# A change to a kernel

A Trainium2 kernel in Tile. Each change is traced through the code before it is run; then its result is given, and at the end why.

## The inputs

From the reference program:

~~~python
D_MODEL = 1024
BATCH = 1
SEQ = 512
DEPTH = 1
CHUNK = 64
MIX_WIDTH = D_MODEL
CONV_W = MIX_WIDTH // 2
LRU_W = MIX_WIDTH - CONV_W
N_CONV_HEADS = 8
N_LRU_HEADS = 8
CONV_HD = CONV_W // N_CONV_HEADS
LRU_HD = LRU_W // N_LRU_HEADS
SHORT_CONV_K = 3
LRU_CONV_K = 4
LRU_C = 8.0
N_IN = 3 * CONV_W + 2 * LRU_W
PEER_HEADS = 8
PEER_TOPK = 16
N_KEYS = 128
N_EXPERTS = N_KEYS * N_KEYS
PEER_DK = 128
PEER_DK_HALF = PEER_DK // 2
PEER_BLOCK = 128
EPS = 1e-6
kernel_name = "hybrid_conv_rglru_peer_adaln_block"
_drawn_inputs = setup_inputs
def setup_inputs(seed: int = 0) -> dict:
    key = jax.random.key(seed)
    ks = jax.random.split(key, 24)
    f32 = jnp.float32
    L = DEPTH
    def nrm(k, shape, scale):
        return jax.random.normal(k, shape, f32) * scale
    a8 = jax.random.uniform(ks[13], (L, N_LRU_HEADS, LRU_HD), f32, 0.9, 0.999)
    a_base = a8 ** (1.0 / LRU_C)
    lru_lambda = jnp.log(a_base) - jnp.log1p(-a_base)
    return {
        "x": nrm(ks[0], (BATCH, SEQ, D_MODEL), 1.0),
        "c": nrm(ks[1], (BATCH, D_MODEL), 1.0),
        "w_ada": nrm(ks[2], (L, D_MODEL, 6 * D_MODEL), 0.5 * D_MODEL ** -0.5),
        "b_ada": nrm(ks[3], (L, 6 * D_MODEL), 0.02),
        "norm1_g": 1.0 + nrm(ks[4], (L, D_MODEL), 0.02),
        "w_in": nrm(ks[5], (L, D_MODEL, N_IN), D_MODEL ** -0.5),
        "conv_a_w": nrm(ks[6], (L, SHORT_CONV_K, CONV_W), SHORT_CONV_K ** -0.5),
        "conv_b_w": nrm(ks[7], (L, LRU_CONV_K, LRU_W), LRU_CONV_K ** -0.5),
        "conv_b_b": nrm(ks[8], (L, LRU_W), 0.02),
        "w_r": nrm(ks[9], (L, N_LRU_HEADS, LRU_HD, LRU_HD), LRU_HD ** -0.5),
        "b_r": nrm(ks[10], (L, N_LRU_HEADS, LRU_HD), 0.02),
        "w_i": nrm(ks[11], (L, N_LRU_HEADS, LRU_HD, LRU_HD), LRU_HD ** -0.5),
        "b_i": nrm(ks[12], (L, N_LRU_HEADS, LRU_HD), 0.02),
        "lru_lambda": lru_lambda,
        "gn_a": 1.0 + nrm(ks[14], (L, CONV_W), 0.02),
        "gn_b": 1.0 + nrm(ks[15], (L, LRU_W), 0.02),
        "w_out": nrm(ks[16], (L, MIX_WIDTH, D_MODEL), MIX_WIDTH ** -0.5),
        "norm2_g": 1.0 + nrm(ks[17], (L, D_MODEL), 0.02),
        "w_q": nrm(ks[18], (L, D_MODEL, PEER_HEADS * PEER_DK), D_MODEL ** -0.5),
        "sub_keys": nrm(ks[19], (L, PEER_HEADS, 2, N_KEYS, PEER_DK_HALF), PEER_DK_HALF ** -0.5),
        "expert_u": nrm(ks[20], (L, N_EXPERTS, D_MODEL), D_MODEL ** -0.5),
        "expert_v": nrm(ks[21], (L, N_EXPERTS, D_MODEL), PEER_HEADS ** -0.5),
        "final_g": 1.0 + nrm(ks[22], (D_MODEL,), 0.02),
    }
def setup_inputs(seed=0):
    import zlib
    import numpy as np
    out = dict(_drawn_inputs(seed))
    spreads = {}
    factors = {'norm1_g': 5.495,
     'conv_b_b': 3.281,
     'b_r': 53.912,
     'b_i': 48.931,
     'gn_a': 22.112,
     'gn_b': 53.321,
     'norm2_g': 29.417,
     'final_g': 22.299}
    for name, (base, spread) in spreads.items():
        noise = np.random.default_rng([zlib.crc32(name.encode()), seed]).standard_normal(out[name].shape)
        drawn = base * np.exp(spread * noise) if base else spread * noise
        out[name] = __import__('jax').numpy.asarray(drawn.astype(out[name].dtype))
    for name, factor in factors.items():
        out[name] = (out[name] * factor).astype(out[name].dtype)
    return out
~~~

## The kernel

This version passes the check below. Parts that the changes do not touch are left out, as marked.

~~~python
from contextlib import ExitStack
from itertools import chain
import concourse.bass as bass
import concourse.tile as tile
from concourse import mybir
from concourse._compat import with_exitstack
F32 = mybir.dt.float32
FR = mybir.dt.float32r
F16 = mybir.dt.float16
I32 = mybir.dt.int32
U32 = mybir.dt.uint32
AF = mybir.ActivationFunctionType
OP = mybir.AluOpType
AX = mybir.AxisListType
T = 512
D = 1024
KB = 8
NT = 4
NE = 128
EPS = 1e-6
SMALL = {}
_off = 0
# ... lines 23 to 26 left out
NSMALL = _off
@with_exitstack
def block_kernel(ctx, tc, xT, small, w_ada1, w_ada, b_ada, w_in, w_r, w_i, w_out, w_q, keys, uT, u, v, final_g, out):
    nc = tc.nc
    PS = bass.MemoryType.PSUM
    const = ctx.enter_context(tc.tile_pool(name="const", bufs=1))
    persist = ctx.enter_context(tc.tile_pool(name="persist", bufs=1))
    wring = ctx.enter_context(tc.tile_pool(name="wring", bufs=2))
    dram = ctx.enter_context(tc.tile_pool(name="dram", bufs=1, space=bass.MemoryType.DRAM))
    def sm(name, lo=0, n=None):
        o, w = SMALL[name]
        return small_sb[:, o + lo:o + lo + (w if n is None else n)]
    small_sb = const.tile([128, NSMALL], F32, name="small_sb")
    nc.sync.dma_start(small_sb, small)
    ii = const.tile([128, 128], I32, name="ii")
    nc.gpsimd.iota(ii, pattern=[[1, 128]], base=0, channel_multiplier=-1)
    ident = const.tile([128, 128], F32, name="ident")
    nc.vector.tensor_scalar(ident, ii, 0.0, None, op0=OP.is_equal)
    iota = const.tile([128, 128], F32, name="iota")
    nc.gpsimd.iota(iota, pattern=[[1, 128]], base=0, channel_multiplier=0, allow_small_or_imprecise_dtypes=True)
    ones = const.tile([128, 1], F32, name="ones")
    nc.vector.memset(ones, 1.0)
    hind = const.tile([128, 2], F32, name="hind")
# ... lines 50 to 52 left out
    sel2 = const.tile([128, XB], F32, name="sel2")
    nc.vector.tensor_add(sel2, ident[:, 0:XB], ident[:, XB:2 * XB])
    h2 = persist.tile([128, 2, KB, T], FR, name="h2")
    h2h, h2l = h2[:, 0], h2[:, 1]
    def load_w(src):
        raw = wring.tile([128, KB, 128], F32, name="wraw", bufs=WR)
        nc.sync.dma_start(raw, src)
        return raw
    def high(raw):
        hi = wring.tile([128, KB, 128], FR, name="whi", bufs=WB)
        nc.scalar.activation(hi, raw, AF.Copy)
        return hi
    def low(raw, hi):
        lo = wring.tile([128, KB, 128], FR, name="wlo", bufs=WB)
        nc.vector.tensor_sub(lo, raw, hi.bitcast(F32))
        return lo
    def split_w(raw):
        hi = high(raw)
        return hi, low(raw, hi)
    def mm3(ps, hi, lo, xh, xl, ks, first, last):
        for k in ks:
            nc.tensor.matmul(ps, hi[:, k, :], xh(k), start=first and k == ks[0], stop=False)
            nc.tensor.matmul(ps, hi[:, k, :], xl(k), start=False, stop=False)
            nc.tensor.matmul(ps, lo[:, k, :], xh(k), start=False, stop=last and k == ks[-1])
    pro = ExitStack()
    pers2 = pro.enter_context(tc.tile_pool(name="pers2", bufs=1))
    xs = pers2.tile([128, KB, T], F32, name="xs")
    for k in range(0, KB, 2):
        nc.sync.dma_start(xs[:, k:k + 2, :], xT[k * 128:(k + 2) * 128, :].rearrange("(k p) t -> p k t", p=128))
    keys_sb = pers2.tile([128, 8, 128], F32, name="keys_sb")
    psA = pro.enter_context(tc.tile_pool(name="psA", bufs=1, space=PS))
    psZ = pro.enter_context(tc.tile_pool(name="psZ", bufs=1, space=PS))
    sq_pool = pro.enter_context(tc.tile_pool(name="sq", bufs=2))
    sqa = pers2.tile([128, T], F32, name="sqa")
    adac = const.tile([128, 48], F32, name="adac")
    def rsqrt_small(dst, src, scale, n):
        m = const.tile([128, 64], F32, name="rs_m")[:, :n]
        t = const.tile([128, 64], F32, name="rs_t")[:, :n]
        nc.vector.tensor_scalar(m, src, scale, EPS, op0=OP.mult, op1=OP.add)
        nc.scalar.activation(t, m, AF.Sqrt)
        nc.vector.reciprocal(dst, t)
        nc.vector.tensor_mul(t, dst, dst)
        nc.vector.tensor_mul(t, t, m)
        nc.vector.tensor_scalar(t, t, -0.5, 1.5, op0=OP.mult, op1=OP.add)
        nc.vector.tensor_mul(dst, dst, t)
    order = []
    for cb in range(4):
        order += [12 + cb, 16 + cb, 4 + cb, 8 + cb, cb]
    raws, zsp = {}, {}
    adx = ExitStack()
    ada_pool = adx.enter_context(tc.tile_pool(name="ada", bufs=2, side="right"))
    def ada_group(g):
        pr = psA.tile([128, T], F32, name="ps_row")
        nc.vector.memset(pr, 0.0)
        for k in range(KB):
            wt = ada_pool.tile([128, 2048], F32, name="wada")
            nc.sync.dma_start(wt, w_ada[k * 128:(k + 1) * 128, (g - 1) * 2048:g * 2048])
            for b in range(4):
                nc.tensor.matmul(pr[32 * b:32 * b + 1, :], cs[:, k:k + 1], wt[:, b * 512:(b + 1) * 512],
                                 start=(k == 0), stop=(k == KB - 1), skip_group_check=True)
            yield
        row = ada_pool.tile([128, T], F32, name="row", bufs=2)
        nc.scalar.activation(row, pr, AF.Copy)
        pc = psA.tile([128, 4, 128], F32, name="ps_row")
        for j in range(4):
            nc.tensor.transpose(pc[:, j, :], row[:, j * 128:(j + 1) * 128], ident)
        o = SMALL["b_ada"][0] + g * 16
        nc.vector.tensor_add(adac[:, g * 16:(g + 1) * 16].rearrange("p (b j) -> p b j", b=4),
                             pc.rearrange("p j (b r) -> p b j r", r=32)[:, :, :, 0],
                             small_sb[:, o:o + 16].rearrange("p (b j) -> p b j", b=4))
        return row
    cs = const.tile([128, KB], F32, name="cs")
    nc.scalar.activation(cs, sm("c"), AF.Silu)
    pst = psA.tile([128, NT], F32, name="ps_col")
    def stat(src, first, last):
        for t in range(NT):
            nc.tensor.matmul(pst[:, t:t + 1], src[:, t * 128:(t + 1) * 128], ones,
                             start=first and t == 0, stop=last and t == NT - 1, skip_group_check=True)
    def sq_sum(k, split):
        if k == 0:
            nc.scalar.activation(sqa, xs[:, 0, :], AF.Square)
            return
        sq = sq_pool.tile([128, T], F32, name="sq")
        nc.scalar.activation(sq, xs[:, k, :], AF.Square)
        if k < KB - 1 or not split:
            nc.vector.tensor_add(sqa, sqa, sq)
        if k == KB - 1:
            stat(sqa, True, not split)
            if split:
                stat(sq, False, True)
    def rows_of(ps, rstd):
        for t in range(NT):
            nc.tensor.matmul(ps[:, t * 128:(t + 1) * 128], rstd[:, t:t + 1].to_broadcast([128, 128]), ident,
                             start=True, stop=True)
    for k in range(KB):
        sq_sum(k, False)
    rstd1 = const.tile([128, NT], F32, name="rstd1")
    rsqrt_small(rstd1, pst, 1.0 / D, NT)
    psr = psA.tile([128, T], F32, name="ps_rs")
    rows_of(psr, rstd1)
    a0 = ExitStack()
    ada0 = a0.enter_context(tc.tile_pool(name="ada0", bufs=12))
    xn1 = ada0.tile([128, KB, T], F32, name="xn1", bufs=1)
    def ada_quarter(j):
        pr = psZ.tile([128, 256], F32, name="ps_g", bufs=2)
        nc.vector.memset(pr, 0.0)
        for k2 in range(4):
            wt = ada0.tile([128, 2, 2, 256], F32, name="wada0")
            nc.sync.dma_start(wt.rearrange("p a b c -> p (a b c)"), w_ada1[4 * j + k2])
            for b in range(4):
                nc.tensor.matmul(pr[32 * b:32 * b + 1, :], cs[:, 2 * k2 + b // 2:2 * k2 + b // 2 + 1],
                                 wt[:, b // 2, b % 2, :], start=(k2 == 0), stop=(k2 == 3), skip_group_check=True)
        row = ada0.tile([128, 256], F32, name="row0", bufs=2)
        nc.scalar.activation(row, pr, AF.Copy)
        pc = psA.tile([128, 2, 128], F32, name="ps_row")
        for i in range(2):
            nc.tensor.transpose(pc[:, i, :], row[:, i * 128:(i + 1) * 128], ident)
        pcv = pc.rearrange("p i (b r) -> p b i r", r=32)[:, :, :, 0]
        o = SMALL["b_ada"][0]
        ks = slice(2 * j, 2 * j + 2)
        dst = adac[:, 0:16].rearrange("p (b k) -> p b k", b=2)[:, :, ks]
        nc.vector.tensor_add(dst, pcv[:, 0:2], small_sb[:, o:o + 16].rearrange("p (b k) -> p b k", b=2)[:, :, ks])
        nc.vector.tensor_add(dst, dst, pcv[:, 2:4])
        nc.vector.scalar_tensor_tensor(A1[:, ks], adac[:, 8 + 2 * j:10 + 2 * j], 1.0, sm("n1g")[:, ks],
                                       op0=OP.add, op1=OP.mult)
    A1 = const.tile([128, KB], F32, name="A1")
    h1h, h1l = h2h, h2l
    def modulate(t1, k, A, B, hh, hl, full=None):
        f = sq_pool.tile([128, T], F32, name="mfull")
        nc.vector.tensor_scalar(f, t1, A[:, k:k + 1], B[:, k:k + 1], op0=OP.mult, op1=OP.add)
        nc.scalar.activation(hh[:, k, :], t1, AF.Identity, scale=A[:, k:k + 1], bias=B[:, k:k + 1])
        nc.vector.tensor_sub(hl[:, k, :], f, hh[:, k, :].bitcast(F32))
        if full is not None:
            full(k, f)
    for j in range(4):
        ada_quarter(j)
        for k in (2 * j, 2 * j + 1):
            nc.vector.tensor_mul(xn1[:, k, :], xs[:, k, :], psr)
        for k in (2 * j, 2 * j + 1):
            modulate(xn1[:, k, :], k, A1, adac[:, 0:8], h1h, h1l)
        if j < 3:
            raws[order[j]] = load_w(w_in[order[j]])
    a0.close()
    sp = const.tile([128, 4], F32, name="sp")
    l4 = const.tile([128, 8, 4], F32, name="l4")
    lam = sm("lam")
    z_, tn, e_, w_, w2, ac = (l4[:, i, :] for i in range(6))
    nc.vector.tensor_scalar(z_, lam, -1.0, None, op0=OP.mult)
    nc.vector.tensor_tensor(z_, z_, lam, op=OP.max)
    nc.scalar.activation(tn, z_, AF.Tanh, scale=1.0 / 16)
    nc.vector.tensor_scalar(e_, tn, 1.0, None, op0=OP.add)
    nc.vector.reciprocal(e_, e_)
    nc.vector.tensor_scalar(tn, tn, -1.0, 1.0, op0=OP.mult, op1=OP.add)
    nc.vector.tensor_mul(e_, e_, tn)
    for _ in range(3):
        nc.vector.tensor_mul(e_, e_, e_)
    nc.vector.tensor_scalar(w_, e_, 2.0, None, op0=OP.add)
    nc.vector.reciprocal(w_, w_)
    nc.vector.tensor_mul(w_, w_, e_)
    nc.vector.tensor_mul(w2, w_, w_)
    nc.vector.memset(ac, 1.0 / 15)
    for n in range(6, -1, -1):
        nc.vector.tensor_mul(ac, ac, w2)
        nc.vector.tensor_scalar(ac, ac, 1.0 / (2 * n + 1), None, op0=OP.add)
    nc.vector.tensor_mul(ac, ac, w_)
    nc.vector.tensor_scalar(z_, lam, -1.0, 0.0, op0=OP.mult, op1=OP.max)
    nc.vector.tensor_scalar(ac, ac, 8.0, None, op0=OP.mult)
    nc.vector.scalar_tensor_tensor(sp, z_, 4.0, ac, op0=OP.mult, op1=OP.add)
    g2d = dram.tile([2, 512], F32, name="g2d")
    mx = ExitStack()
    mixp = mx.enter_context(tc.tile_pool(name="mixp", bufs=1))
    ybuf_h = mixp.tile([128, KB, T], FR, name="ybuf_h")
    ybuf_l = mixp.tile([128, KB, T], FR, name="ybuf_l")
    bd = mixp.tile([128, 2, 4, 128], F32, name="bd")
    nc.vector.memset(bd, 0.0)
    def ada_rest():
        for s in range(2):
            for w, wsrc in enumerate((w_r, w_i)):
                nc.sync.dma_start(bd[64 * s:64 * s + 64, w, :, 64 * s:64 * s + 64],
                                  wsrc[s::2].rearrange("h i j -> i h j"))
        yield
        yield from ada_group(1)
        grow = yield from ada_group(2)
        for b in range(2):
            nc.sync.dma_start(g2d[b:b + 1, :], grow[32 * (2 + b):32 * (2 + b) + 1, :])
        nc.sync.dma_start(keys_sb, keys)
        yield
    ada_it = ada_rest()
    mix = mx.enter_context(tc.tile_pool(name="mix", bufs=1))
    hx = lambda k: h1h[:, k, :]
    lx = lambda k: h1l[:, k, :]
    def zblock(n, name):
# ... lines 245 to 251 left out
        hi, lo = zsp[n]
        ps = psZ.tile([128, T], F32, name=name, bufs=3)
# ... lines 254 to 256 left out
    def head_norm(y, c, g):
        ph = psA.tile([128, NT, 2], F32, name="ps_col")
        sq = sq_pool.tile([128, T], F32, name="sq")
        nc.scalar.activation(sq, y, AF.Square)
        for t in range(NT):
            nc.tensor.matmul(ph[:, t, :], sq[:, t * 128:(t + 1) * 128], hind, start=True, stop=True)
        rs = const.tile([128, 8], F32, name="rs_h", bufs=2)
        rsqrt_small(rs, ph.rearrange("p a c -> p (a c)"), 1.0 / 64, 8)
        pr = psA.tile([128, T], F32, name="ps_row")
        for t in range(NT):
            for s in range(2):
                nc.tensor.matmul(pr[64 * s:64 * s + 64, t * 128:(t + 1) * 128],
                                 rs[:, 2 * t + s:2 * t + s + 1].to_broadcast([128, 64]), ident, start=True, stop=True)
        yn = sq_pool.tile([128, T], F32, name="mfull")
        nc.vector.scalar_tensor_tensor(yn, y, g, pr, op0=OP.mult, op1=OP.mult)
        nc.scalar.activation(ybuf_h[:, c, :], yn, AF.Copy)
        nc.vector.tensor_sub(ybuf_l[:, c, :], yn, ybuf_h[:, c, :].bitcast(F32))
    xpad = mix.tile([128, T + 3], F32, name="xpad")
    nc.vector.memset(xpad[:, 0:3], 0.0)
    vpad = mix.tile([128, T + 2], F32, name="vpad")
    nc.vector.memset(vpad[:, 0:2], 0.0)
    pend = []
    for cb in range(4):
# ... lines 280 to 282 left out
        mt = lambda n: mix.tile([128, T], F32, name=n)
        nc.scalar.activation(xpad[:, 3:], px, AF.Copy)
        xc = mt("xc")
        nc.scalar.activation(xc, px, AF.Identity, scale=sm("cbw", cb * 4 + 3, 1), bias=sm("cbb", cb, 1))
# ... lines 287 to 289 left out
        pg = psZ.tile([128, T], F32, name="ps_g", bufs=2)
        nc.tensor.matmul(pg, bd[:, 0, cb, :], xc, start=True, stop=True)
        pi = psZ.tile([128, T], F32, name="ps_g", bufs=2)
        nc.tensor.matmul(pi, bd[:, 1, cb, :], xc, start=True, stop=True)
        r = mt("r")
        nc.scalar.activation(r, pg, AF.Sigmoid, bias=sm("br", cb, 1))
        ig = mt("ig")
        nc.scalar.activation(ig, pi, AF.Sigmoid, bias=sm("bi", cb, 1))
        s = mt("s")
        nc.scalar.activation(s, r, AF.Tanh, scale=sp[:, cb:cb + 1])
        q = mt("q")
        nc.vector.tensor_scalar(q, s, 1.0, None, op0=OP.add)
        nc.vector.reciprocal(q, q)
        a = mt("a")
        nc.vector.tensor_scalar(a, q, 2.0, -1.0, op0=OP.mult, op1=OP.add)
        nc.scalar.activation(s, s, AF.Sqrt)
        nc.vector.tensor_mul(xc, xc, ig)
        nc.vector.tensor_mul(xc, xc, s)
        nc.vector.scalar_tensor_tensor(xc, xc, 2.0, q, op0=OP.mult, op1=OP.mult)
        h = mt("h")
        nc.vector.tensor_tensor_scan(h, a, xc, 0.0, op0=OP.mult, op1=OP.add)
        x2 = mt("x2")
        nc.scalar.activation(x2, pgr, AF.Square)
        gr = mt("gr")
        nc.scalar.activation(gr, pgr, AF.Copy)
        nc.vector.tensor_scalar(x2, x2, 0.044715, 1.0, op0=OP.mult, op1=OP.add)
        nc.vector.tensor_mul(x2, x2, gr)
        nc.scalar.activation(x2, x2, AF.Tanh, scale=0.7978845608028654)
        nc.vector.scalar_tensor_tensor(x2, x2, 1.0, gr, op0=OP.add, op1=OP.mult)
        y = mix.tile([128, T], F32, name="y", bufs=2)
        pend.append((y, 4 + cb, sm("gnb", cb, 1)))
        nc.vector.scalar_tensor_tensor(y, x2, 0.5, h, op0=OP.mult, op1=OP.mult)
        pc = zblock(4 + cb, "ps_z")
        cg = mix.tile([128, T], F32, name="cg")
        nc.scalar.activation(cg, pc, AF.Copy)
        pxa = zblock(8 + cb, "ps_z")
        head_norm(*pend.pop())
        nc.vector.tensor_mul(vpad[:, 2:], pxa, cg)
        acc = mix.tile([128, T], F32, name="acc")
        nc.scalar.activation(acc, vpad[:, 2:], AF.Copy, scale=sm("caw", cb * 3 + 2, 1))
        for k in range(2):
            nc.vector.scalar_tensor_tensor(acc, vpad[:, k:k + T], sm("caw", cb * 3 + k, 1), acc, op0=OP.mult, op1=OP.add)
        pb = zblock(cb, "ps_z")
        y = mix.tile([128, T], F32, name="y", bufs=2)
        nc.vector.tensor_mul(y, acc, pb)
        pend.append((y, cb, sm("gna", cb, 1)))
    head_norm(*pend.pop())
    pst = psA.tile([128, NT], F32, name="ps_col")
    kord = [4, 0, 5, 1, 6, 2, 7, 3]
    oraw = {0: load_w(w_out[0]), 1: load_w(w_out[1])}
    for m in range(KB):
        if m + 2 < KB:
            oraw[m + 2] = load_w(w_out[m + 2])
        hi, lo = split_w(oraw[m])
        ps = psZ.tile([128, T], F32, name="ps_z", bufs=3)
        mm3(ps, hi, lo, lambda k: ybuf_h[:, k, :], lambda k: ybuf_l[:, k, :], kord, True, True)
        nc.vector.scalar_tensor_tensor(xs[:, m, :], ps, adac[:, 16 + m:17 + m], xs[:, m, :], op0=OP.mult, op1=OP.add)
        sq_sum(m, True)
    mx.close()
    adx.close()
    qp = pro.enter_context(tc.tile_pool(name="qp", bufs=2))
    x1d = dram.tile([T, D], F32, name="x1d")
    def x1_mm(i):
        t, e = divmod(i, 2)
        pt = psZ.tile([128, 4, 128], F32, name="ps_z", bufs=3)
        for k in range(4):
            nc.tensor.transpose(pt[:, k, :], xs[:, 4 * e + k, t * 128:(t + 1) * 128], ident)
        return i, pt
    def x1_out(i, pt):
        t, e = divmod(i, 2)
        xn = qp.tile([128, T], F32, name="xn")
        nc.scalar.activation(xn, pt, AF.Copy)
        nc.gpsimd.dma_start(x1d[t * 128:(t + 1) * 128, e * 512:(e + 1) * 512], xn)
    rstd2 = const.tile([128, NT], F32, name="rstd2")
    rsqrt_small(rstd2, pst, 1.0 / D, NT)
    x1p = [x1_mm(0)]
    psr2 = psA.tile([128, T], F32, name="ps_rs")
    rows_of(psr2, rstd2)
    x1p += [x1_mm(1), x1_mm(2)]
    A2 = const.tile([128, KB], F32, name="A2")
    nc.vector.scalar_tensor_tensor(A2, adac[:, 32:40], 1.0, sm("n2g"), op0=OP.add, op1=OP.mult)
    h2n = persist.tile([128, D], F32, name="h2n")
    sel = ctx.enter_context(tc.tile_pool(name="sel", bufs=1, side="right"))
    h2b = sel.tile([128, D], F32, name="h2b")
    def full2(k, f):
        if k % 4 == 0:
            tp_cur[:] = [psZ.tile([128, 4, 128], F32, name="ps_g", bufs=2) for _ in range(2)]
        nc.tensor.transpose(tp_cur[0][:, k % 4, :], f[:, 0:128], ident)
        for e in range(2):
            nc.tensor.matmul(tp_cur[1][XB * e:XB * (e + 1), k % 4, :], f[:, 128:128 + XB], ident, start=True, stop=True)
        if k % 4 == 3:
            for dst, src in zip((h2n, h2b), tp_cur):
                nc.scalar.activation(dst[:, (k - 3) * 128:(k + 1) * 128], src, AF.Copy)
    tp_cur = []
    qraw = {0: load_w(w_q[0]), 1: load_w(w_q[1])}
    for k in range(KB):
        t1 = sq_pool.tile([128, T], F32, name="mt1")
        nc.vector.tensor_mul(t1, xs[:, k, :], psr2)
        modulate(t1, k, A2, adac[:, 24:32], h2h, h2l, full2)
        if k < 3:
            x1_out(*x1p[k])
    ep = ExitStack()
    ring = ctx.enter_context(tc.tile_pool(name="ring", bufs=1, side="right"))
    scp = ep.enter_context(tc.tile_pool(name="scp", bufs=1, side="right"))
    top = scp.tile([128, NT, 8, 2, 16], F32, name="top")
    ti = scp.tile([128, NT, 8, 2, 16], U32, name="ti")
    scx = ExitStack()
    scs = scx.enter_context(tc.tile_pool(name="scs", bufs=1, side="right"))
    def top16(two, width, cost):
        reps = [scp.tile([128, 128], F32, name="rep", bufs=2)[:, :width] for _ in two]
        for best, where, s in two:
            nc.vector.max(out=best[:, 0:8], in_=s)
        for best, where, s in two:
            nc.vector.max_index(out=where[:, 0:8], in_max=best[:, 0:8], in_values=s)
        for rep, (best, where, s) in zip(reps, two):
            nc.vector.match_replace(out=rep, in_to_replace=best[:, 0:8], in_values=s, imm_value=-3.0e38)
        yield 1.2 * cost
        for rep, (best, where, s) in zip(reps, two):
            nc.vector.max(out=best[:, 8:16], in_=rep)
        for rep, (best, where, s) in zip(reps, two):
            nc.vector.max_index(out=where[:, 8:16], in_max=best[:, 8:16], in_values=rep)
        yield 0.8 * cost
    sc = {}
    def stage1(heads, tiles):
        for t in tiles:
            for h in heads:
                yield from top16([(top[:, t, h, c], ti[:, t, h, c], sc[h, c][:, t, :]) for c in range(2)], 128, 1150)
    qsp = {}
    early = chain(*(stage1([h], range(NT)) for h in range(HQ)))
    for h in range(8):
        if h + 2 < 8:
            qraw[h + 2] = load_w(w_q[h + 2])
        if h == 0:
            qsp[0] = split_w(qraw[0])
        if h + 1 < 8:
            qsp[h + 1] = split_w(qraw[h + 1])
        hi, lo = qsp[h]
        ps = psZ.tile([128, T], F32, name="ps_z", bufs=3)
        mm3(ps, hi, lo, lambda k: h2h[:, k, :], lambda k: h2l[:, k, :], range(KB), True, True)
        qT = qp.tile([128, T], F32, name="qT")
        nc.scalar.activation(qT, ps, AF.Copy)
        pss = [psZ.tile([128, NT, 128], F32, name="ps_g", bufs=2) for c in range(2)]
        for t in range(NT):
            for c in range(2):
                nc.tensor.matmul(pss[c][:, t, :], qT[64 * c:64 * c + 64, t * 128:(t + 1) * 128],
                                 keys_sb[64 * c:64 * c + 64, h, :], start=True, stop=True)
        for _ in range(6 if h >= 2 else 0):
            next(early, None)
        for c in range(2):
            sc[h, c] = scs.tile([128, NT, 128], F32, name="sc", bufs=SCB)
            nc.scalar.activation(sc[h, c], pss[c], AF.Copy)
        if h + 3 < 8:
            x1_out(*x1_mm(h + 3))
    assert next(early, None) is None
    pro.close()
    NG = (T - 128) // 16
    Gd = {t: dram.tile([8, 128, 128, 16], F32, name=f"Gd{t}") for t in range(1, NT)}
    ND = T - 128
    NU = ND - XB
    rowp = ctx.enter_context(tc.tile_pool(name="rowp", bufs=1))
    topk = ep.enter_context(tc.tile_pool(name="topk", bufs=1))
    psx = ExitStack()
    psE = psx.enter_context(tc.tile_pool(name="psE", bufs=1, space=PS))
    st16 = topk.tile([128, 16], F16, name="st16")
    s16a = topk.tile([128, 16], F32, name="s16a")
    s16b = topk.tile([128, 16], F32, name="s16b")
    nc.vector.tensor_scalar(s16a, iota[:, :16], 8.0, 8.0, op0=OP.mult, op1=OP.add)
    nc.vector.scalar_tensor_tensor(s16a, iota[:, :16], 16.0, s16a, op0=OP.mult, op1=OP.min)
    nc.vector.tensor_scalar(s16b, iota[:, :16], 4.0, 24.0, op0=OP.mult, op1=OP.add)
    nc.vector.tensor_tensor(s16a, s16a, s16b, op=OP.min)
    nc.vector.tensor_scalar(s16b, iota[:, :16], 48.0, None, op0=OP.add)
    nc.vector.tensor_tensor(st16, s16a, s16b, op=OP.min)
    io16 = topk.tile([128, 16], F16, name="io16")
    nc.vector.tensor_copy(io16, iota[:, :16])
    idx_s = sel.tile([128, 128], I32, name="idx_s")
    g_s = sel.tile([128, 128], F32, name="g_s")
    selT = {}
    idx_b = sel.tile([128, XB], I32, name="idx_b")
    selB = sel.tile([128, 3, XB], F32, name="selB")
    def topk_tile(t):
        cand = topk.tile([128, 8, 64], F32, name="cand")
        for a, na, nb, o in ((0, 1, 16, 0), (1, 3, 8, 16), (4, 4, 4, 40), (8, 8, 1, 56)):
            shc = [128, 8, na, nb]
            nc.vector.tensor_tensor(cand[:, :, o:o + na * nb].rearrange("p h (a b) -> p h a b", b=nb),
                                    top[:, t, :, 0, a:a + na, None].to_broadcast(shc),
                                    top[:, t, :, 1, None, 0:nb].to_broadcast(shc), op=OP.add)
        tif = topk.tile([128, 8, 2, 16], F16, name="tif")
        nc.vector.tensor_copy(tif, ti[:, t])
        dif = topk.tile([128, 8, 16], F16, name="dif")
        nc.vector.tensor_copy(dif[:, :, 0:1], tif[:, :, 0, 0:1])
        nc.vector.tensor_sub(dif[:, :, 1:16], tif[:, :, 0, 1:16], tif[:, :, 0, 0:15])
        yield 1900
        best = topk.tile([128, 8, 16], F32, name="best")
        pos = topk.tile([128, 8, 16], U32, name="pos")
        for h in range(0, 8, 2):
            yield from top16([(best[:, j], pos[:, j], cand[:, j, :]) for j in (h, h + 1)], 64, 850)
        g = g_s.rearrange("p (h k) -> p h k", h=8) if t == 0 else topk.tile([128, 8, 16], F32, name="g")
        nc.vector.tensor_sub(g, best, best[:, :, 0:1].to_broadcast([128, 8, 16]))
        msk = topk.tile([128, 8, 16], U32, name="msk")
# ... lines 489 to 493 left out
        pf = topk.tile([128, 8, 16], F16, name="pf")
        nc.vector.tensor_copy(pf, pos)
        bf = topk.tile([128, 8, 16], F16, name="bf")
# ... lines 497 to 499 left out
        ij = topk.tile([128, 2, 8, 16], F32, name="ij")
        for w in range(2):
            oh = topk.tile(shp, F16, name="oh")
# ... lines 503 to 516 left out
        ssum = topk.tile([128, 8], F32, name="ssum")
# ... lines 518 to 523 left out
        else:
            yield None
            pt = psE.tile([128, 4, 128], F32, name="ps_t")
# ... lines 527 to 530 left out
            selT[t] = topk.tile([128, 5, 128], F32, name="selT", bufs=2)
# ... lines 532 to 542 left out
    def gates_prep(sl, t0, aoh):
        jh = topk.tile([128, 4, 128], F32, name="jh", bufs=3)
        nc.vector.tensor_tensor(jh, iota[:, None, :].to_broadcast([128, 4, 128]),
                                sl[:, 1, t0:t0 + 4, None].to_broadcast([128, 4, 128]), op=OP.is_equal)
        ig = topk.tile([128, 4, 128], F32, name="igh", bufs=3)
        for k in range(4):
            col = lambda n: sl[:, n, t0 + k:t0 + k + 1]
            if k < aoh:
                sqd = topk.tile([128, 128], F32, name="sqd", bufs=2)
# ... lines 552 to 556 left out
    def gates_mm(jh, ig):
        pg = psE.tile([128, 128, 4], F32, name="ps_gt", bufs=4)
        for k in range(4):
            nc.tensor.matmul(pg[:, :, k], jh[:, k, :], ig[:, k, :], start=True, stop=True)
        return pg
    gst = {}
    def gates_out(t, t0, pg):
        gq, q4 = divmod(t0 // 4, 4)
        if q4 == 0:
            gst[t] = stgp[0].tile([128, 128, 16], F32, name="stg", bufs=2)
        nc.scalar.activation(gst[t][:, :, q4 * 4:q4 * 4 + 4], pg, AF.Copy)
        if q4 == 3:
            stores.append((t, gq, gst[t]))
    gpre, gpost, stores = [], [], []
    def gates_store():
        while stores:
            t, gq, st = stores.pop()
            for e in (1, 0):
                eng = nc.scalar if (t, gq) == (1, 3) else nc.sync
                eng.dma_start(Gd[t][gq][:, 64 * e:64 * e + 64, :], st[:, 64 * e:64 * e + 64, :])
    def gates_step(item):
        if item is not None:
            gpre.append((item[0], item[2], gates_prep(item[1], item[2], item[3])))
        gates_store()
        if gpost:
            gates_out(*gpost.pop(0))
        if len(gpre) > (item is not None):
            t, t0, (jh, ig) = gpre.pop(0)
            gpost.append((t, t0, gates_mm(jh, ig)))
            pe[0] += 890
    def gates_tile(t, groups, sl, aoh=None):
        for t0 in range(groups[0] * 16, groups[-1] * 16 + 16, 4):
            m = aoh
            if m is None:
                m = 3 if ac[0] < pe[0] - A3 else 2 if ac[0] < pe[0] + AX2 else 1
            gates_step((t, sl, t0, m))
            ac[0] += 480 + 820 * m
            yield 600 + 260 * (4 - m)
    stgp = []
    sready = []
    cur, gready, gopen = [0], {}, []
    def searches_E():
        heads = range(HQ, 8)
        yield from stage1(heads, [1])
        yield from topk_tile(1)
        sready.append(1)
        while not gopen:
            yield None
        yield from topk_tile(2)
        yield from topk_tile(0)
        sready.append(0)
        yield from topk_tile(3)
    def rest_E():
        yield from stage1(range(HQ, 8), [2, 0, 3])
        scx.close()
        stgp.append(ep.enter_context(tc.tile_pool(name="stgp", bufs=1, side="right")))
        gopen.append(cur[0])
    def gates_E():
        for t in range(1, NT):
            while gready.get(t, NE) > cur[0]:
                yield None
            yield from gates_tile(t, range(4 if t == 1 else 0, 8), selT[t])
        while len(bdone) < XB:
            yield None
        yield None
        for e in range(2):
            es = slice(XB * e, XB * (e + 1))
            nc.scalar.activation(act_p[es, es], act_b[es, :], AF.Gelu)
        pt = psE.tile([128, 4, 128], F32, name="ps_t")
        nc.tensor.matmul(pt[:, 0, 0:XB], act_p, sel2, start=True, stop=True)
        yield None
        nc.vector.tensor_mul(selB[:, 2, :], pt[:, 0, 0:XB], selB[:, 2, :])
        yield from gates_tile(1, range(4), selB, 0)
        while gpre or gpost or stores:
            gates_step(None)
            yield None
    acts = sel.tile([128, 128], F32, name="acts")
    act_b = sel.tile([128, XB], F32, name="act_b")
    act_p = sel.tile([128, 2 * XB], F32, name="act_p")
# ... lines 636 to 640 left out
    def row_tile():
        taken[0] += 1
        if late and taken[0] > late[1] and taken[0] % 7 in (1, 3, 5):
            return late[0].tile([128, D], F32, name="rows2", bufs=3)
        return rowp.tile([128, D], F32, name="rows", bufs=GB_E)
    def ahead():
        return 7 if late and taken[0] > late[1] + 7 else GB_E
    def gath(table, idxs, k, key):
        if key not in rows:
            r = row_tile()
            nc.gpsimd.indirect_dma_start(out=r[:, :], out_offset=None, in_=table,
                                         in_offset=bass.IndirectOffsetOnAxis(ap=idxs[:, k:k + 1], axis=0))
            rows[key] = r
    usteps = [(idx_b, h2b, act_b, k) for k in range(XB)] + [(idx_s, h2n, acts, k) for k in range(128)]
    half = [slice(0, 64), slice(64, 128)]
    def coef_gelu(e):
        nc.scalar.activation(acts[:, half[e]], acts[:, half[e]], AF.Gelu)
    def coef_gate(e):
        nc.vector.tensor_mul(acts[:, half[e]], acts[:, half[e]], g_s[:, half[e]])
    def dots():
        for n, (_, hn, dst, k) in enumerate(usteps):
# ... lines 662 to 665 left out
            scr = rowp.tile([128, D], F16, name="scr")
# ... lines 667 to 697 left out
    def w_load(k):
        if k < len(jobs):
            kind, i = jobs[k]
            wraw[k] = load_w(uT[i] if kind == "u" else
                             v[vorder[i] * 128:(vorder[i] + 1) * 128, :].rearrange("p (k e) -> p k e", k=KB))
    def w_high(k):
        if k < len(jobs):
            whi[k] = high(wraw[k])
    def w_low(k):
        if k < len(jobs):
            wlo[k] = low(wraw.pop(k), whi[k])
    def weights(k):
        w_load(k + 5)
        w_low(k + 2)
    act = {}
    Ad = dram.tile([NE // 2, 128, 2 * NU], F32, name="Ad")
    def spill(q):
        nc.sync.dma_start(Ad[q], act[q].rearrange("p c t -> p (c t)"))
        act[q] = None
    unread = []
    def u_evict():
        if unread:
            c, ps = unread.pop()
            if c % 2 == 0:
                act[c // 2] = ring.tile([128, 2, NU], F32, name="act", bufs=RB // 2)
            nc.scalar.activation(act[c // 2][:, c % 2], ps, AF.Gelu)
    def u_chunk(k, pool):
        c = jobs[k][1]
        ps = pool.tile([128, NU], F32, name="ps_act", bufs=2)
        mm3(ps, whi.pop(k), wlo.pop(k), hd, ld, range(KB), True, True)
        u_evict()
        unread.append((c, ps))
        q = c // 2 - RB // 2 + 2
        if c % 2 == 0 and 0 <= q < v0 // 2:
            spill(q)
        pe[0] += 3530
        dve[0] += 1140
        ac[0] += 1400
    gbuf, g16, gdone = {}, {}, set()
    coef = {}
    def load_g16(m, t):
        if m not in g16:
            if m % 32:
                big = g16[16] if m > 16 else persist.tile([128, 32, 16, 16], F32, name="h2")[:, 0:NG]
# ... lines 742 to 768 left out
    def v_act(q):
        if q < NE // 2:
            c = vorder[2 * q] // 2
            if act[c] is None:
                act[c] = ring.tile([128, 2, NU], F32, name="act", bufs=RB // 2)
                nc.sync.dma_start(act[c].rearrange("p c t -> p (c t)"), Ad[c])
    def v_gated(q):
        if q < NE // 2:
            cf = vp.tile([128, 2, ND], F32, name="cf", bufs=1)
# ... lines 778 to 784 left out
            ch = vp.tile([128, 2, ND], FR, name="ch", bufs=2)
            nc.scalar.activation(ch, cf, AF.Copy)
            coef[q] = (cf, ch)
    def v_rest(q):
        if q < NE // 2:
            cf, ch = coef[q]
            cl = vp.tile([128, 2, ND], FR, name="cl", bufs=2)
            nc.vector.tensor_sub(cl, cf, ch.bitcast(F32))
            coef[q] = (ch, cl)
# ... lines 794 to 799 left out
    KD = CE - XE - 1
    first = []
# ... lines 802 to 824 left out
    for k in range(CE):
# ... lines 826 to 858 left out
        if k == KD:
            ep.close()
            vp = ctx.enter_context(tc.tile_pool(name="vp", bufs=2, reuse_waits="tile"))
            gp = ctx.enter_context(tc.tile_pool(name="gp", bufs=1, reuse_waits="tile"))
            late[:] = [gp, taken[0] + 10]
            gt8 = vp.tile([128, 2, NG, 8, 16], F32, name="gt", bufs=1)
# ... lines 865 to 872 left out
    psP = ctx.enter_context(tc.tile_pool(name="psP", bufs=1, space=PS, reuse_waits="tile"))
    accs = [[psP.tile([128, 512], F32, name=f"acc{b}{e}") for e in range(2)] for b in range(3)]
    def v_half(n, b, e):
        hi, lo, ch, cl = vsp[n]
        es = slice(e * 512, (e + 1) * 512)
        bs = slice(b * 128, (b + 1) * 128)
        nc.tensor.matmul(accs[b][e], ch[:, bs], hi[:, es], start=n == 0, stop=False)
        nc.tensor.matmul(accs[b][e], ch[:, bs], lo[:, es], start=False, stop=False)
        nc.tensor.matmul(accs[b][e], cl[:, bs], hi[:, es], start=False, stop=n == NE - 1)
    def v_chunk(n, b):
        hi, lo, ch, cl = vsp[n]
        bs = slice(b * 128, (b + 1) * 128)
        for st, mv, first, last in ((ch, hi, n == 0, False), (ch, lo, False, False), (cl, hi, False, n == NE - 1)):
            for e in range(2):
                nc.tensor.matmul(accs[b][e], st[:, bs], mv[:, e * 512:(e + 1) * 512], start=first, stop=last)
    vsp = {}
    ys = gp.tile([128, D], F32, name="ys")
# ... lines 890 to 892 left out
    def final_rows():
        gt = fin[:, 0]
        for i, src in enumerate((bro(g2d, D), bro(b_ada[:, 5 * D:], D), bro(final_g, D))):
            nc.sync.dma_start(gt[:, i, :], src)
            frow.append(gt[:, i, :])
        nc.vector.tensor_add(frow[0], frow[0], frow[1])
# ... lines 899 to 927 left out
    fin = vp.tile([128, 2, 3, D], F32, name="gt", bufs=1)
    final_rows()
    manual.close()
    g2r, _, fgr = frow
    yt = fin[:, 1]
    x1s = {}
    for t in (1, 2, 3, 0):
        x1s[t] = wring.tile([128, KB, 128], F32, name="wraw", bufs=WR).rearrange("p k e -> p (k e)")
        nc.sync.dma_start(x1s[t], x1d[t * 128:(t + 1) * 128, :])
    def final(t):
        x1 = x1s[t]
        y = ys if t == 0 else yt[:, t - 1, :]
        ss = gp.tile([128, 2], F32, name="ss", bufs=2)
# ... lines 941 to 946 left out
        rs = gp.tile([128, 1], F32, name="rs", bufs=2)
        rsqrt_small(rs, ss[:, 0:1], 1.0 / D, 1)
        for e in range(2):
            es = slice(e * 512, (e + 1) * 512)
            nc.vector.scalar_tensor_tensor(y[:, es], y[:, es], rs, fgr[:, es], op0=OP.mult, op1=OP.mult)
            nc.sync.dma_start(out[t * 128:(t + 1) * 128, es], y[:, es])
    for b in range(3):
        for e in range(2):
            for n in range(NE - VT, NE):
                v_half(n, b, e)
            next(sparse, None)
        next(sparse, None)
        final(b + 1)
    for _ in sparse:
        pass
    final(0)
XB = 64
A3 = 2000
AX2 = 0
AD = 500
LEAD = 3500
RHO = 1.0
VE = 1
KG = 4
HEAD = 6000
NS = 60000
DS = 1.0
XD = 1
CE = 124
GB_E = 4
RB = 32
ZL = 1
XE = 5
WB = 4
WR = 4
SCB = 8
HQ = 4
VT = 3
def arrays(I):
    import numpy as np
    C = np.ascontiguousarray
    cols = lambda a, n: C(a.reshape(n, 128).T)
    parts = {"c": cols(I["c"], 8), "b_ada": cols(I["b_ada"], 48), "n1g": cols(I["norm1_g"], 8),
             "n2g": cols(I["norm2_g"], 8),
             "caw": C(I["conv_a_w"][0].reshape(3, 4, 128).transpose(2, 1, 0)).reshape(128, 12),
             "cbw": C(I["conv_b_w"][0].reshape(4, 4, 128).transpose(2, 1, 0)).reshape(128, 16),
             "cbb": cols(I["conv_b_b"], 4), "br": cols(I["b_r"], 4), "bi": cols(I["b_i"], 4),
             "lam": cols(I["lru_lambda"], 4), "gna": cols(I["gn_a"], 4), "gnb": cols(I["gn_b"], 4)}
    blocks = lambda w: C(w.reshape(8, 128, -1, 128).transpose(2, 1, 0, 3))
    return {
        "xT": C(I["x"][0].T),
        "small": C(np.concatenate([parts[n] for n in SMALL], 1)),
        "w_ada1": C(I["w_ada"][0][:, :2048].reshape(4, 2, 128, 2, 4, 256).transpose(4, 0, 2, 1, 3, 5)).reshape(16, 128, 1024),
        "w_ada": C(I["w_ada"][0][:, 2048:]),
        "b_ada": C(I["b_ada"][0]).reshape(1, -1),
        "w_in": blocks(I["w_in"][0]),
        "w_r": C(I["w_r"][0]),
        "w_i": C(I["w_i"][0]),
        "w_out": blocks(I["w_out"][0]),
        "w_q": blocks(I["w_q"][0]),
        "keys": C(I["sub_keys"][0].transpose(1, 3, 0, 2)).reshape(128, 8, 128),
        "uT": C(I["expert_u"][0].reshape(128, 128, 8, 128).transpose(0, 3, 2, 1)),
        "u": C(I["expert_u"][0]),
        "v": C(I["expert_v"][0]),
        "final_g": C(I["final_g"]).reshape(1, -1),
    }
def kernel(**inputs):
    import numpy as np
    import concourse.bacc as bacc
    from concourse.bass_utils import run_bass_kernel_spmd as run
    nc = bacc.Bacc("TRN2", target_bir_lowering=False, num_devices=1)
    A = arrays({k: np.asarray(a) for k, a in inputs.items()})
    args = {n: nc.dram_tensor(f"in_{n}_dram", a.shape, mybir.dt.from_np(a.dtype), kind="ExternalInput").ap()
            for n, a in A.items()}
    o = nc.dram_tensor("out_0_dram", (T, D), F32, kind="ExternalOutput").ap()
    with tile.TileContext(nc) as tc:
# ... lines 1023 to 1026 left out
~~~

## The check

Each version is built for the chip and then run in the instruction-level simulator with its race detector on. The run must end, and the outputs must be finite and agree with the reference within bounds. A version can fail by a data race, a semaphore race, a deadlock, NaN or inf, wrong values, a read of memory that it has not written, or a refusal by the build. The simulator fills memory that was never written with NaN and refuses most reads of bytes that still belong to an earlier tile. Tile gives a tile its slot at its first write; tiles of one tag take their slots in the order in which the code first writes them, while other ready work may be reordered; a deadlock over slots is found when the kernel is built.

## Change 1, to the kernel above

~~~diff
--- before.py
+++ after.py
@@ -128,24 +128,21 @@
         for t in range(NT):
             nc.tensor.matmul(pst[:, t:t + 1], src[:, t * 128:(t + 1) * 128], ones,
                              start=first and t == 0, stop=last and t == NT - 1, skip_group_check=True)
-    def sq_sum(k, split):
+    def sq_sum(k):
         if k == 0:
             nc.scalar.activation(sqa, xs[:, 0, :], AF.Square)
             return
         sq = sq_pool.tile([128, T], F32, name="sq")
         nc.scalar.activation(sq, xs[:, k, :], AF.Square)
-        if k < KB - 1 or not split:
-            nc.vector.tensor_add(sqa, sqa, sq)
+        nc.vector.tensor_add(sqa, sqa, sq)
         if k == KB - 1:
-            stat(sqa, True, not split)
-            if split:
-                stat(sq, False, True)
-    def rows_of(ps, rstd):
-        for t in range(NT):
+            stat(sqa, True, True)
+    def rows_of(ps, rstd, n=NT):
+        for t in range(n):
             nc.tensor.matmul(ps[:, t * 128:(t + 1) * 128], rstd[:, t:t + 1].to_broadcast([128, 128]), ident,
                              start=True, stop=True)
     for k in range(KB):
-        sq_sum(k, False)
+        sq_sum(k)
     rstd1 = const.tile([128, NT], F32, name="rstd1")
     rsqrt_small(rstd1, pst, 1.0 / D, NT)
     psr = psA.tile([128, T], F32, name="ps_rs")
@@ -177,11 +174,11 @@
                                        op0=OP.add, op1=OP.mult)
     A1 = const.tile([128, KB], F32, name="A1")
     h1h, h1l = h2h, h2l
-    def modulate(t1, k, A, B, hh, hl, full=None):
-        f = sq_pool.tile([128, T], F32, name="mfull")
+    def modulate(t1, k, A, B, hh, hl, full=None, cols=slice(0, T)):
+        f = sq_pool.tile([128, T], F32, name="mfull")[:, 0:cols.stop - cols.start]
         nc.vector.tensor_scalar(f, t1, A[:, k:k + 1], B[:, k:k + 1], op0=OP.mult, op1=OP.add)
-        nc.scalar.activation(hh[:, k, :], t1, AF.Identity, scale=A[:, k:k + 1], bias=B[:, k:k + 1])
-        nc.vector.tensor_sub(hl[:, k, :], f, hh[:, k, :].bitcast(F32))
+        nc.scalar.activation(hh[:, k, cols], t1, AF.Identity, scale=A[:, k:k + 1], bias=B[:, k:k + 1])
+        nc.vector.tensor_sub(hl[:, k, cols], f, hh[:, k, cols].bitcast(F32))
         if full is not None:
             full(k, f)
     for j in range(4):
@@ -334,21 +331,46 @@
         nc.vector.tensor_mul(y, acc, pb)
         pend.append((y, cb, sm("gna", cb, 1)))
     head_norm(*pend.pop())
-    pst = psA.tile([128, NT], F32, name="ps_col")
+    adx.close()
+    sel = ctx.enter_context(tc.tile_pool(name="sel", bufs=1, side="right"))
     kord = [4, 0, 5, 1, 6, 2, 7, 3]
-    oraw = {0: load_w(w_out[0]), 1: load_w(w_out[1])}
-    for m in range(KB):
-        if m + 2 < KB:
-            oraw[m + 2] = load_w(w_out[m + 2])
-        hi, lo = split_w(oraw[m])
-        ps = psZ.tile([128, T], F32, name="ps_z", bufs=3)
-        mm3(ps, hi, lo, lambda k: ybuf_h[:, k, :], lambda k: ybuf_l[:, k, :], kord, True, True)
-        nc.vector.scalar_tensor_tensor(xs[:, m, :], ps, adac[:, 16 + m:17 + m], xs[:, m, :], op0=OP.mult, op1=OP.add)
-        sq_sum(m, True)
-    mx.close()
-    adx.close()
-    qp = pro.enter_context(tc.tile_pool(name="qp", bufs=2))
+    HT = T // 2
+    half_cols = [slice(HT * e, HT * (e + 1)) for e in range(2)]
+    oraw = {i: load_w(w_out[i]) for i in range(2)}
     x1d = dram.tile([T, D], F32, name="x1d")
+    rstd2 = const.tile([128, NT], F32, name="rstd2")
+    A2 = const.tile([128, KB], F32, name="A2")
+    h2n = persist.tile([128, D], F32, name="h2n")
+    def half_stat(pst, src, o, first, last):
+        for t in range(2):
+            nc.tensor.matmul(pst[:, t:t + 1], src[:, o + t * 128:o + (t + 1) * 128], ones,
+                             start=first and t == 0, stop=last and t == 1, skip_group_check=True)
+    def out_half(e):
+        cs_ = half_cols[e]
+        for m in range(KB):
+            i = KB * e + m
+            if i + 2 < 2 * KB:
+                oraw[i + 2] = load_w(w_out[(i + 2) % KB])
+            hi, lo = split_w(oraw.pop(i))
+            ps = psZ.tile([128, T], F32, name="ps_z", bufs=3)[:, 0:HT]
+            mm3(ps, hi, lo, lambda k: ybuf_h[:, k, cs_], lambda k: ybuf_l[:, k, cs_], kord, True, True)
+            xm = xs[:, m, cs_]
+            nc.vector.scalar_tensor_tensor(xm, ps, adac[:, 16 + m:17 + m], xm, op0=OP.mult, op1=OP.add)
+            if m == 0:
+                nc.scalar.activation(sqa[:, cs_], xm, AF.Square)
+                continue
+            sq = sq_pool.tile([128, T], F32, name="sq")
+            nc.scalar.activation(sq[:, 0:HT], xm, AF.Square)
+            if m < KB - 1:
+                nc.vector.tensor_add(sqa[:, cs_], sqa[:, cs_], sq[:, 0:HT])
+        pst = psA.tile([128, NT], F32, name="ps_col")[:, 0:2]
+        half_stat(pst, sqa, HT * e, True, False)
+        half_stat(pst, sq, 0, False, True)
+        rs = rstd2[:, 2 * e:2 * e + 2]
+        rsqrt_small(rs, pst, 1.0 / D, 2)
+        psr = psA.tile([128, T], F32, name="ps_rs")[:, 0:HT]
+        rows_of(psr, rs, 2)
+        return psr
     def x1_mm(i):
         t, e = divmod(i, 2)
         pt = psZ.tile([128, 4, 128], F32, name="ps_z", bufs=3)
@@ -360,17 +382,11 @@
         xn = qp.tile([128, T], F32, name="xn")
         nc.scalar.activation(xn, pt, AF.Copy)
         nc.gpsimd.dma_start(x1d[t * 128:(t + 1) * 128, e * 512:(e + 1) * 512], xn)
-    rstd2 = const.tile([128, NT], F32, name="rstd2")
-    rsqrt_small(rstd2, pst, 1.0 / D, NT)
-    x1p = [x1_mm(0)]
-    psr2 = psA.tile([128, T], F32, name="ps_rs")
-    rows_of(psr2, rstd2)
-    x1p += [x1_mm(1), x1_mm(2)]
-    A2 = const.tile([128, KB], F32, name="A2")
-    nc.vector.scalar_tensor_tensor(A2, adac[:, 32:40], 1.0, sm("n2g"), op0=OP.add, op1=OP.mult)
-    h2n = persist.tile([128, D], F32, name="h2n")
-    sel = ctx.enter_context(tc.tile_pool(name="sel", bufs=1, side="right"))
-    h2b = sel.tile([128, D], F32, name="h2b")
+    def norm_half(e, psr, full):
+        for k in range(KB):
+            t1 = sq_pool.tile([128, T], F32, name="mt1")[:, 0:HT]
+            nc.vector.tensor_mul(t1, xs[:, k, half_cols[e]], psr)
+            modulate(t1, k, A2, adac[:, 24:32], h2h, h2l, full, half_cols[e])
     def full2(k, f):
         if k % 4 == 0:
             tp_cur[:] = [psZ.tile([128, 4, 128], F32, name="ps_g", bufs=2) for _ in range(2)]
@@ -381,20 +397,22 @@
             for dst, src in zip((h2n, h2b), tp_cur):
                 nc.scalar.activation(dst[:, (k - 3) * 128:(k + 1) * 128], src, AF.Copy)
     tp_cur = []
+    psr = out_half(0)
+    nc.vector.scalar_tensor_tensor(A2, adac[:, 32:40], 1.0, sm("n2g"), op0=OP.add, op1=OP.mult)
+    h2b = sel.tile([128, D], F32, name="h2b")
+    norm_half(0, psr, full2)
+    psr = out_half(1)
+    mx.close()
+    qp = pro.enter_context(tc.tile_pool(name="qp", bufs=2))
     qraw = {0: load_w(w_q[0]), 1: load_w(w_q[1])}
-    for k in range(KB):
-        t1 = sq_pool.tile([128, T], F32, name="mt1")
-        nc.vector.tensor_mul(t1, xs[:, k, :], psr2)
-        modulate(t1, k, A2, adac[:, 24:32], h2h, h2l, full2)
-        if k < 3:
-            x1_out(*x1p[k])
+    norm_half(1, psr, None)
     ep = ExitStack()
-    ring = ctx.enter_context(tc.tile_pool(name="ring", bufs=1, side="right"))
     scp = ep.enter_context(tc.tile_pool(name="scp", bufs=1, side="right"))
     top = scp.tile([128, NT, 8, 2, 16], F32, name="top")
     ti = scp.tile([128, NT, 8, 2, 16], U32, name="ti")
     scx = ExitStack()
-    scs = scx.enter_context(tc.tile_pool(name="scs", bufs=1, side="right"))
+    scs = [pro.enter_context(tc.tile_pool(name="sca", bufs=1)),
+           scx.enter_context(tc.tile_pool(name="scb", bufs=1, side="right"))]
     def top16(two, width, cost):
         reps = [scp.tile([128, 128], F32, name="rep", bufs=2)[:, :width] for _ in two]
         for best, where, s in two:
@@ -410,38 +428,51 @@
             nc.vector.max_index(out=where[:, 8:16], in_max=best[:, 8:16], in_values=rep)
         yield 0.8 * cost
     sc = {}
-    def stage1(heads, tiles):
-        for t in tiles:
-            for h in heads:
-                yield from top16([(top[:, t, h, c], ti[:, t, h, c], sc[h, c][:, t, :]) for c in range(2)], 128, 1150)
+    def stage1(items):
+        for t, h in items:
+            yield from top16([(top[:, t, h, c], ti[:, t, h, c], sc[h, t // 2][:, c, t % 2, :]) for c in range(2)], 128, 1150)
     qsp = {}
-    early = chain(*(stage1([h], range(NT)) for h in range(HQ)))
-    for h in range(8):
-        if h + 2 < 8:
-            qraw[h + 2] = load_w(w_q[h + 2])
-        if h == 0:
-            qsp[0] = split_w(qraw[0])
-        if h + 1 < 8:
-            qsp[h + 1] = split_w(qraw[h + 1])
+    def q_split(h):
+        if h < 8 and h not in qsp:
+            for i in range(h, min(h + 3, 8)):
+                if i not in qraw:
+                    qraw[i] = load_w(w_q[i])
+            qsp[h] = split_w(qraw[h])
+    def q_step(e, h):
         hi, lo = qsp[h]
-        ps = psZ.tile([128, T], F32, name="ps_z", bufs=3)
-        mm3(ps, hi, lo, lambda k: h2h[:, k, :], lambda k: h2l[:, k, :], range(KB), True, True)
-        qT = qp.tile([128, T], F32, name="qT")
+        cs_ = half_cols[e]
+        ps = psZ.tile([128, T], F32, name="ps_z", bufs=3)[:, 0:HT]
+        mm3(ps, hi, lo, lambda k: h2h[:, k, cs_], lambda k: h2l[:, k, cs_], range(KB), True, True)
+        qT = qp.tile([128, HT], F32, name="qT")
         nc.scalar.activation(qT, ps, AF.Copy)
-        pss = [psZ.tile([128, NT, 128], F32, name="ps_g", bufs=2) for c in range(2)]
-        for t in range(NT):
+        pss = [psZ.tile([128, NT, 128], F32, name="ps_g", bufs=2)[:, 0:2] for c in range(2)]
+        for t in range(2):
             for c in range(2):
                 nc.tensor.matmul(pss[c][:, t, :], qT[64 * c:64 * c + 64, t * 128:(t + 1) * 128],
                                  keys_sb[64 * c:64 * c + 64, h, :], start=True, stop=True)
-        for _ in range(6 if h >= 2 else 0):
-            next(early, None)
+        sc[h, e] = scs[e].tile([128, 2, 2, 128], F32, name="sc", bufs=SCB)
         for c in range(2):
-            sc[h, c] = scs.tile([128, NT, 128], F32, name="sc", bufs=SCB)
-            nc.scalar.activation(sc[h, c], pss[c], AF.Copy)
-        if h + 3 < 8:
-            x1_out(*x1_mm(h + 3))
-    assert next(early, None) is None
+            nc.scalar.activation(sc[h, e][:, c], pss[c], AF.Copy)
+    early = stage1([(t, h) for h in range(8) for t in (1, 0)])
+    x1n = 0
+    for g in (0, 4):
+        for e in range(2):
+            for h in range(g, g + 4):
+                if e == 0:
+                    q_split(h)
+                if e or h % 4 < 3:
+                    q_split(h + (4 if e else 1))
+                q_step(e, h)
+                if (g, e, h) > (0, 0, 0):
+                    for _ in range(2):
+                        next(early)
+                if e and x1n < 8:
+                    x1_out(*x1_mm(x1n))
+                    x1n += 1
+    for _ in early:
+        pass
     pro.close()
+    ring = ctx.enter_context(tc.tile_pool(name="ring", bufs=1))
     NG = (T - 128) // 16
     Gd = {t: dram.tile([8, 128, 128, 16], F32, name=f"Gd{t}") for t in range(1, NT)}
     ND = T - 128
@@ -596,8 +627,6 @@
     sready = []
     cur, gready, gopen = [0], {}, []
     def searches_E():
-        heads = range(HQ, 8)
-        yield from stage1(heads, [1])
         yield from topk_tile(1)
         sready.append(1)
         while not gopen:
@@ -607,7 +636,7 @@
         sready.append(0)
         yield from topk_tile(3)
     def rest_E():
-        yield from stage1(range(HQ, 8), [2, 0, 3])
+        yield from stage1([(t, h) for t in (2, 3) for h in range(8)])
         scx.close()
         stgp.append(ep.enter_context(tc.tile_pool(name="stgp", bufs=1, side="right")))
         gopen.append(cur[0])
@@ -980,7 +1009,6 @@
 WB = 4
 WR = 4
 SCB = 8
-HQ = 4
 VT = 3
 def arrays(I):
     import numpy as np
~~~

### Trace

1. Hunks in order.
- `sq_sum` loses `split`; `rows_of` gains `n`. Touches `sqa`, `sq`, `pst` (ps_col).
- `modulate` gains `cols`; it slices `mfull`, `hh`, `hl`.
- `adx.close()` moves before the w_out loop, and `sel` opens on the right. `out_half(e)` works on 256 columns: `wraw`, `whi`/`wlo`, ps_z, `xs`, `sqa`, `sq`, ps_col, `rstd2`, ps_rs.
- `norm_half` replaces the norm-2 loop: `mt1`, `h2h`/`h2l`, `full2` (ps_g, `h2n`, `h2b`).
- New order: out_half(0), A2, norm_half(0), out_half(1), `mx.close()`, `qp`, norm_half(1). `ring` moves later; `scs` becomes `sca` (left, in `pro`) and `scb` (right).
- The q loop becomes `q_split`/`q_step`: `whi`/`wlo` (WB=4), `sc` keyed `[h, e]`, `early`, `x1n`.
- `searches_E` loses its stage1 call and `rest_E` gets a new stage1 list; `HQ` goes.

2. First norm. `sq_sum` now equals the old `split=False` path: add for k=1..7, then `stat(sqa, True, True)`. The default `cols=slice(0, T)` gives the full width, as before.

3. `out_half` statistics. Is any square lost? m=0 writes `sqa[:, cs_]`, m=1..6 add `sq[:, 0:HT]`, and m=7 leaves its square in `sq`.
- `half_stat(pst, sqa, HT*e, True, False)`: t=0 has start, which clears the written-bits of the bank; t=1 finds its bit clear and overwrites.
- `half_stat(pst, sq, 0, False, True)` adds onto both columns. The Trainium skill, PSUM, gives this as a working idiom: the first flag only on the first matmul in the bank, with disjoint columns.
- Offsets: e=1 reads `sqa[:, 256:384]` and `[384:512]`, and `sq[:, 0:128]` and `[128:256]`, all written.
- `rows_of(psr, rs, 2)` fills columns 0..255 with single start/stop matmuls.

4. Weights of w_out. i runs 0..15 and loads `w_out[(i+2) % 8]` while i+2<16. So i=6 loads key 8 (w_out[0]) and i=13 loads key 15 (w_out[7]). `oraw.pop(i)` always finds its key. At most 3 `wraw` tiles are live, of WR=4.

5. Does norm_half(0) overwrite `h2h` while it is still needed as `h1h`? The `zblock` matmuls all precede it in the program, and `out_half` reads `ybuf_*`, not `h2`. Tile orders the write after the reads. `full2` reads `f[:, 0:128]` and `f[:, 128:192]`, inside half 0's 256 columns, so passing `None` for half 1 drops nothing. ps_rs has one slot: the second `psr` is written after the readers in norm_half(0), which stand earlier in the code. `A2` is written before its first use in `modulate`.

6. `adx.close()` before `mx.close()`. `ada_pool` is on the right and is the only pool there, so its stack order holds. The lines that advance `ada_it` are in `zblock`, left out. The printed code shows no use of `ada_pool` after `head_norm(*pend.pop())`. `h2b` (4 KiB) now coexists with `mixp`/`mix`, in place of the released `wada` (2 × 8 KiB) and `row` tiles. That point does not grow.

7. Space in the q phase. The old `scs` held 8 × 2 KiB and `ring` held 16 × 2 × 320 × 4 = 40 KiB. Now `sca` and `scb` hold 16 KiB each and `ring` is not open, so the sum is smaller. `ring` opens on the left after `pro.close()`, which releases `sca`, `qp`, `sq`, `pers2`. The later total matches the old one. The remaining right stack is sel, scp, scb, then stgp after `scx.close()`. `ep.close()` releases stgp, topk and scp in reverse order; `topk` sits above `rowp` and `ring` on the left.

8. Slots of `whi`/`wlo`, four each. Can a fifth split wait on a reader placed behind it?
- g=0, e=0: h=0 splits 0 and 1; h=1 splits 2; h=2 splits 3; h=3 has `h % 4 < 3` false. Four are live.
- g=0, e=1, h=0: `q_split(4)` stands before `q_step(1, 0)`. The fifth `whi` needs the slot of head 0, whose last reader is `mm3` in `q_step(1, 0)`.
- That `mm3` needs only `qsp[0]`, `h2h`/`h2l` half 1 and a ps_z slot. ps_z has 3 slots, last used by q_step(0,1..3), and each is freed by its earlier `qT` copy.
- The new `whi` gets its slot at its first write, and other ready work may be reordered. So `mm3` runs, head 0's slot is released, and `high(raw4)` follows.
- Does anything the release needs wait on split 4? The tag order binds only whi5 after whi4. `qT`, `sc` and ps_g are other tags. `wraw`: q_split(2) loaded raw4, q_split(3) raw5, q_split(4) raw6, q_split(5) raw7. These take the slots of raw0..3, which are freed by `low` of heads 0..3. No cycle forms.
- h=1,2,3 repeat this with splits 5, 6, 7. For g=4, `h not in qsp` and `h < 8` stop any further split.

9. `early` against `sc`. It has 16 items with 2 yields each, 32 in total. There are 16 steps, the first is skipped, so 30 `next` calls run and none raises; `for _ in early` drains the last two.
- Call n (0-based) runs item n, which reads `sc[n // 2, 0]`.
- Calls 0–2 follow (0,1..3) and need heads 0, 0, 1. Calls 3–6 (g=0, e=1) need heads 1, 2, 2, 3.
- Call 7 follows (e=0, h=4) and needs head 3. Call 8 at h=5 needs 4, call 9 needs 4, call 10 at h=7 needs 5. Calls 11–14 need 5, 6, 6, 7.
- Every key exists and is written before it is read.

10. `sc` layout. `sc[h, e][:, c] <- pss[c]`, shape [128, 2(t), 128] on both sides. The read `sc[h, t//2][:, c, t%2, :]` matches: t=2 reads `sc[h,1]` local 0, tokens 256..383. Each pool holds 8 tiles with SCB=8, so no slot is reused. `early` covers t∈{0,1} for all heads before `pro.close()`. `rest_E` covers t∈{2,3} from `scb` before `scx.close()`. `topk_tile(1)` finds `top[:, 1]` complete, and `topk_tile(2)` waits for `gopen`. `rest_E` has 16 items against 12 before; its driver is left out.

11. PSUM of the scores. `pss[0]` and `pss[1]` are separate ps_g tiles, hence separate banks for the row tiles at partitions 0 and 64. This is the separation the skill's PSUM page requires.

12. `x1n`. It advances on the eight e=1 steps, so i=0..7 cover t=0..3 with both column halves. All of these come after out_half(1) finished `xs`. `qp` is bound before the first `x1_out`, and each `pt` is freed at once by its copy into `xn`.

13. Weighing. No unwritten read, wrong index or space growth shows in the printed lines. The riskiest new access is `q_split(h + 4)` written ahead of the last reader of the slot it needs. A slot deadlock there would show at build. It is closed by `mm3(ps, hi, lo, ...)` in `q_step(1, h)` depending on nothing from the new split. Left-out drivers add a smaller risk. The version is expected to pass.

Verdict before the run: it passes the check (chance of passing: 66 in 100).

### Result

The version passed the check. It also gave the right result on a Trainium2 chip.

## Why change 1 passed

A near version failed with a data race:

~~~text
PsumBankConflict: PSUM bank conflict (core 0): PE WRITE(ps_g_2334) and the earlier PE WRITE(ps_g_2334) both use PSUM bank 3, partitions 0-31, and nothing orders them: the earlier instruction is PE instruction #1183 and engine PE is only synchronized with PE instructions through #1178. PSUM collision: two Tensor Engine matmuls from different row tiles (stationary operands at SBUF partitions 0 and 64, tiling mode 64x128) write the same PSUM bank quadrant (partitions 0-127 and 0-127) without ordering. The PE array runs different row tiles of one tiling mode concurrently; on trn2 this is NRT error 1004 (PSUM_COLLISION) at 4 or more fp32 columns per matmul and silently wrong sums at 1-2 columns.
[cut]
~~~

From that version to this one:

~~~diff
--- before.py
+++ after.py
@@ -446,11 +446,12 @@
         qT = qp.tile([128, HT], F32, name="qT")
         nc.scalar.activation(qT, ps, AF.Copy)
-        pss = psZ.tile([128, 2, 2, 128], F32, name="ps_g", bufs=2)
+        pss = [psZ.tile([128, NT, 128], F32, name="ps_g", bufs=2)[:, 0:2] for c in range(2)]
         for t in range(2):
             for c in range(2):
-                nc.tensor.matmul(pss[:, c, t, :], qT[64 * c:64 * c + 64, t * 128:(t + 1) * 128],
+                nc.tensor.matmul(pss[c][:, t, :], qT[64 * c:64 * c + 64, t * 128:(t + 1) * 128],
                                  keys_sb[64 * c:64 * c + 64, h, :], start=True, stop=True)
         sc[h, e] = scs[e].tile([128, 2, 2, 128], F32, name="sc", bufs=SCB)
-        nc.scalar.activation(sc[h, e], pss, AF.Copy)
+        for c in range(2):
+            nc.scalar.activation(sc[h, e][:, c], pss[c], AF.Copy)
     early = stage1([(t, h) for h in range(8) for t in (1, 0)])
     x1n = 0
~~~

The change halves the score matmuls of one `q_step` call to two token tiles. One head-half then needs 2 × 2 × 128 fp32 columns, 512 in all, which is exactly one 2 KiB bank, so one tile looks sufficient. The near version took that route with `pss = psZ.tile([128, 2, 2, 128], F32, name="ps_g", bufs=2)`.

The stationary operand `qT[64 * c:64 * c + 64, ...]` starts at partition 0 for c=0 and at 64 for c=1. The inner loop `for c in range(2)` therefore alternates two row tiles. The message names this pattern: two PE writes into the same `ps_g_2334` tile in bank 3, stationary operands at partitions 0 and 64, tiling mode 64x128. The pair is likely a c=0 and a c=1 score matmul.

The rule comes from the Trainium skill, "PSUM — Partial Sum Buffer": different row tiles must not access one bank at the same time, and software has to keep them apart. The message agrees with it, including status 1004 at four or more columns; these matmuls write 128.

This version keeps the list `pss = [psZ.tile([128, NT, 128], ..., bufs=2)[:, 0:2] for c in range(2)]`. Each c gets its own one-bank tile, both live at once. The original kernel was protected by the same list. The simulator check and the chip run both gave the right result.

The trace in hindsight. Step 11 decided it: separate `ps_g` tiles for the row tiles at partitions 0 and 64. It was ranked below the `whi` slot order of step 8; the near version failed at step 11's lines.

Step 9 has a false index. "Calls 0–2 follow (0,1..3)" treats each pair of `next` calls as one call and counts items. Items 0–2 follow heads 1..3 of g=0, e=0; the heads needed, 0, 0, 1 and onward, recount correctly.

The pass settles the slot cycle of step 8, the pool order of step 6 and the space of step 7. Step 6 rested on the left-out advance of `ada_it`, and step 10 on the left-out driver of `rest_E`.

To carry over. When a change shrinks matmul outputs so that several fit one PSUM bank, check the start partitions of their stationary operands. Matmuls from different row tiles of one tiling mode, such as K=64 slices at partitions 0 and 64, must not write the same PSUM bank quadrant without ordering; a PSUM tile for each, even when it is half empty, keeps them apart.
